# A change to a kernel

A Trainium2 kernel in Tile. Each change is traced through the code before it is run; then its result is given, and at the end why.

## The inputs

From the reference program:

~~~python
D_MODEL = 2048
BATCH = 1
SEQ = 512
DEPTH = 1
DEC_BATCH = 8
DEC_SEQ = 4
PAST_LEN = 1024
PAGE_SIZE = 128
N_BRANCH = 4
BRANCH_W = D_MODEL // N_BRANCH
CHUNK = 128
A_GROUPS = 4
A_GDIM = BRANCH_W // A_GROUPS
CONV_W = 31
H_C = 4
HD = BRANCH_W // H_C
Q_BLOCK = 128
FORGET_BIAS = 3.0
N_MEM = 256
H_M = 4
HD_M = BRANCH_W // H_M
IN_COLS = 12 * BRANCH_W + H_C + N_BRANCH * D_MODEL
ALPHA = (2 * DEPTH) ** 0.25
BETA = (8 * DEPTH) ** -0.25
LN_EPS = 1e-5
kernel_name = 'hybrid_gated_fox_gmlp_conv_step'
_first_inputs = setup_inputs
_narrow_inputs = setup_inputs
~~~

The reference program's inputs, by name, type and shape:

~~~text
x_prompt: float32 [1, 512, 2048]
x_sample: float32 [8, 4, 2048]
mem_prompt: float32 [1, 256, 2048]
cache_k: float32 [1, 80, 128, 4, 128]
cache_v: float32 [1, 80, 128, 4, 128]
cache_logf: float32 [1, 80, 128, 4]
cache_mem_k: float32 [1, 8, 256, 4, 128]
cache_mem_v: float32 [1, 8, 256, 4, 128]
state_conv: float32 [1, 8, 30, 512]
page_table: int32 [8, 8]
w_in: float32 [1, 2048, 14340]
w_mem_k: float32 [1, 2048, 512]
w_mem_v: float32 [1, 2048, 512]
ln_v_g: float32 [1, 512]
ln_v_b: float32 [1, 512]
w_s: float32 [1, 4, 128, 128]
b_s: float32 [1, 4, 128]
w_dw: float32 [1, 31, 512]
b_dw: float32 [1, 512]
ln_c_g: float32 [1, 512]
ln_c_b: float32 [1, 512]
w_pw: float32 [1, 512, 512]
b_pw: float32 [1, 512]
b_f: float32 [1, 4]
w_branch: float32 [1, 4, 512, 2048]
w_out: float32 [1, 2048, 2048]
ln_g: float32 [1, 2048]
ln_b: float32 [1, 2048]
~~~

## The kernel

This version passes the check below. Parts that the changes do not touch are left out, as marked.

~~~python
from contextlib import ExitStack
import concourse.bass as bass
import concourse.tile as tile
from concourse import mybir
from concourse._compat import with_exitstack
F32 = mybir.dt.float32
F32R = mybir.dt.float32r
I32 = mybir.dt.int32
AF = mybir.ActivationFunctionType
ALU = mybir.AluOpType
AX = mybir.AxisListType
D = 2048
BW = 512
KT = D // 128
HALF = 272
NB = 8
NPG = 8
EPS = 1e-5
ALPHA = 2.0 ** 0.25
QS = 128.0 ** -0.5
NEG = -1e30
U_A, V_A, G_A, A_B, B_B, G_B, Q_C, K_C, V_C, F_C = [i * BW for i in range(10)]
G_C = F_C + 4
Q_M = G_C + BW
G_M = Q_M + BW
GATE = G_M + BW
class Side:
    def __init__(self):
        self.q = ([], [])
        self.post = []
    def add(self, gen, chain):
        self.q[chain].append(gen)
        return gen
    def later(self, f):
        self.post.append(f)
    def flush(self):
        while self.post:
            self.post.pop(0)()
    def _run(self, c):
        try:
            return next(self.q[c][0])
        except StopIteration:
            self.q[c].pop(0)
    def step(self, n):
        n = list(n)
        for i in range(max(n)):
            for c in range(2):
                if i < n[c] and self.q[c] and self._run(c):
                    n[c] = 0
    def finish(self, *gens):
        for g in gens:
            for c in range(2):
                while g in self.q[c]:
                    self._run(c)
                    self.flush()
class Piece:
    def __init__(self, **kw):
        self.steps = (2, 1)
        self.after = None
        self.evac = None
        self.__dict__.update(kw)
@with_exitstack
def hybrid_step(ctx: ExitStack, tc: tile.TileContext, I, O):
    nc = tc.nc
    V, S, G, T, SP = nc.vector, nc.scalar, nc.gpsimd, nc.tensor, nc.sync
    const = ctx.enter_context(tc.tile_pool(name="const", bufs=1))
    big = ctx.enter_context(tc.tile_pool(name="big", bufs=1))
    acc_p = ctx.enter_context(tc.tile_pool(name="acc", bufs=4, space=bass.MemoryType.PSUM))
    ps_p = ctx.enter_context(tc.tile_pool(name="ps", bufs=4, space=bass.MemoryType.PSUM))
    cnt = [0]
    def nm(p):
        cnt[0] += 1
        return f"{p}{cnt[0]}"
    def slot(shape, dt=F32, n="slot"):
        return big.tile(shape, dt, tag="slot", bufs=17, name=nm(n))
    def kt_t(shape, dt=F32, n="kt"):
        return big.tile(shape, dt, tag="kt", bufs=3, name=nm(n))
    def s2(shape, dt=F32, n="s2"):
        return big.tile(shape, dt, tag="s2", bufs=4, name=nm(n))
    def st(shape, dt=F32, n="st"):
        return big.tile(shape, dt, tag="st", bufs=8, name=nm(n))
    def ps():
        return ps_p.tile([128, 512], F32, tag="ps", name=nm("ps"))
    def accb():
        return acc_p.tile([128, 512], F32, tag="acc", name=nm("acc"))
    def ct(shape, dt=F32, n="c"):
        return const.tile(shape, dt, name=nm(n))
    w_in = I["w_in"][0]
    w_branch = I["w_branch"][0]
    w_out = I["w_out"][0]
    xp = I["x_prompt"][0]
    xs = I["x_sample"].rearrange("b t c -> (b t) c")
    memp = I["mem_prompt"][0]
    ck = I["cache_k"][0].rearrange("n p h d -> (n p) (h d)")
    cv = I["cache_v"][0].rearrange("n p h d -> (n p) (h d)")
    clf = I["cache_logf"][0].rearrange("n p h -> n (p h)")
    cmk = I["cache_mem_k"][0]
    cmv = I["cache_mem_v"][0]
    side = Side()
    ident = ct([128, 128], n="ident")
    caus = ct([128, 128], n="caus")
    blku = ct([32, 32], n="blku")
    expd = ct([32, 128], n="expd")
    mnew = ct([128, 32], n="mnew")
    mhead = ct([128, 4], n="mhead")
    vsC = ct([64, 512], n="vsC")[32:64]
    ncr = ct([128, 256], F32R, n="ncr")
    nsel = ct([128, 2, 4], F32R, n="nsel")
    idx = big.tile([128, 64], I32, tag="ph", bufs=1, name="idx")
    stats = ct([128, 40], n="stats")
    bf8 = ct([8, 1], n="bf8")
    eps = ct([128, 1], n="eps")
    lf = ct([128, 5, 4], n="lf")
    cq = ct([128, 4, 4], n="cq")
    def tri(out, n, sign, op, fill):
        G.affine_select(out=out, in_=out, pattern=[[sign, n]], base=0, channel_multiplier=-sign,
                        compare_op=op, fill=fill)
    def consts_first():
        G.memset(ident, 0.0)
        G.affine_select(out=ident, in_=ident, pattern=[[-1, 128]], base=0, channel_multiplier=1,
                        compare_op=ALU.not_equal, fill=1.0)
    def consts_rest():
        pf = st([128, 1], n="pf")
        G.iota(pf, pattern=[[0, 1]], base=0, channel_multiplier=1, allow_small_or_imprecise_dtypes=True)
        G.dma_start(out=idx, in_=I["page_table"].rearrange("b g -> (b g)").partition_broadcast(128))
        V.tensor_scalar(out=idx, in0=idx, scalar1=128.0, scalar2=pf, op0=ALU.mult, op1=ALU.add)
        G.memset(eps, EPS)
        V.memset(bf8, 0.0)
        G.dma_start(out=bf8[0:4], in_=I["b_f"].rearrange("o h -> h o"))
        G.memset(caus, 0.0)
        tri(caus, 128, -1, ALU.is_ge, NEG)
        G.memset(blku, 1.0)
        tri(blku, 32, 1, ALU.is_ge, 0.0)
        G.affine_select(out=blku, in_=blku, pattern=[[-4, 8], [0, 4]], base=0, channel_multiplier=1,
                        compare_op=ALU.is_ge, fill=0.0)
        V.tensor_copy(out=expd.rearrange("p (h y) -> p h y", h=4), in_=blku.unsqueeze(1).to_broadcast([32, 4, 32]))
        V.tensor_reduce(out=mhead, in_=ident.rearrange("p (h y) -> p h y", h=4), axis=AX.X, op=ALU.add)
        V.memset(ncr.bitcast(F32), 0.0)
        V.memset(nsel.bitcast(F32), 0.0)
        for r in range(0, 128, 32):
            V.tensor_copy(out=nsel[r:r + 32, r // 64], in_=ident[r:r + 32, r:r + 4])
    def t_mnew():
        for _ in range(6):
            yield
        b = ps()
        T.transpose(b[:, 0:32], expd, ident[0:32, 0:32])
        V.tensor_scalar(out=mnew, in0=b[:, 0:32], scalar1=-1.0, scalar2=-NEG, op0=ALU.add, op1=ALU.mult)
        yield
    def t_cconv():
        w = s2([124, 128], n="wdwr")
        G.dma_start(out=w, in_=I["w_dw"][0].rearrange("j (c p) -> (j c) p", p=128))
        c = s2([16, 128], n="cstr")
        for i, k in enumerate(("b_dw", "ln_c_g", "ln_c_b", "b_pw")):
            G.dma_start(out=c[4 * i:4 * i + 4], in_=I[k].rearrange("o (c p) -> (o c) p", p=128))
        for _ in range(4):
            yield
        b = ps()
        T.transpose(b[:, 0:124], w, ident[0:124, 0:124])
        T.transpose(b[:, 128:144], c, ident[0:16, 0:16])
        t = big.tile([128, 140], F32, tag="ph", bufs=1, name="wdwc")
        V.tensor_copy(out=t[:, 0:124], in_=b[:, 0:124])
        V.tensor_copy(out=t[:, 124:140], in_=b[:, 128:144])
        B["wdw"] = t[:, 0:124].rearrange("p (j c) -> p j c", j=31)
        B["cst"] = t[:, 124:140]
        yield
    xhl = [None] * 4
    xraw = [None] * 4
    def x_load(kg):
        a = slot([128, 4, 512], n="xr")
        b = kt_t([16, 2, 512], n="xsr")
        SP.dma_start(out=a, in_=xp[:, kg * 512:(kg + 1) * 512].rearrange("(j p) c -> p j c", p=128))
        SP.dma_start(out=b, in_=xs[:, kg * 512:(kg + 1) * 512].rearrange("(j p) c -> p j c", p=16))
        xraw[kg] = (a, b)
    def split(hi, lo, src):
        S.activation(out=hi, in_=src, func=AF.Copy)
        V.tensor_tensor(out=lo, in0=src, in1=hi.bitcast(F32), op=ALU.subtract)
    def split_later(hi, lo, src):
        S.activation(out=hi, in_=src, func=AF.Copy)
        side.later(lambda: V.tensor_tensor(out=lo, in0=src, in1=hi.bitcast(F32), op=ALU.subtract))
    def x_make(kg):
        a, b = xraw[kg]
        h = slot([128, 4, 2, HALF], F32R, n="xh")
        l = slot([128, 4, 2, HALF], F32R, n="xl")
        for k in range(4):
            for hf in range(2):
                p = ps()
                for j in range(2):
                    T.transpose(p[:, j * 128:(j + 1) * 128], a[:, 2 * hf + j, k * 128:(k + 1) * 128], ident)
                T.transpose(p[:, 256:272], b[:, hf, k * 128:(k + 1) * 128], ident[0:16, 0:16])
                split(h[:, k, hf, :], l[:, k, hf, :], p[:, 0:HALF])
        xhl[kg] = (h, l)
    pieces = []
    def std_load(p):
        p.raw = big.tile([128, 4, 256], F32, tag="raw", bufs=3, name=nm("raw"))
        SP.dma_start(out=p.raw, in_=p.src.rearrange("(k p) c -> p k c", p=128))
    def std_conv(p):
        p.w = big.tile([128, 2, 4, 256], F32R, tag="whl", bufs=3, name=nm("whl"))
        split_later(p.w[:, 0], p.w[:, 1], p.raw)
    def std_mm(p):
        mv = p.mov()
        for c in range(2):
            side.step(p.steps)
            if p.first:
                p.st[c] = [accb() for _ in p.parts]
            for k in range(4):
                for wp, mp in ((0, 0), (0, 1), (1, 0)):
                    for i, (lo, hi) in enumerate(p.parts):
                        T.matmul(out=p.st[c][i][:, 0:hi - lo], lhsT=p.w[:, wp, k, c * 128:(c + 1) * 128],
                                 rhs=mv[mp][:, k, lo:hi],
                                 start=p.first and k == 0 and wp == 0 and mp == 0,
                                 stop=p.last and k == 3 and wp == 1)
            side.flush()
        if p.last:
            p.later = evac_col(p, 0)
    def evac_col(p, c):
        return [p.fn(c, i, p.st[c][i][:, 0:hi - lo]) for i, (lo, hi) in enumerate(p.parts)]
    def std_evac(p):
        for f in p.later + evac_col(p, 1):
            if f:
                f()
    def add_pair(src, movs, fn, done=None, parts=((0, HALF), (HALF, 2 * HALF)), steps=(2, 1), after=None):
        s = {}
        n = len(movs)
        for g in range(n):
            p = Piece(src=src[g * 512:(g + 1) * 512], mov=movs[g], first=g == 0, last=g == n - 1, st=s, fn=fn,
                      load=std_load, conv=std_conv, mm=std_mm, parts=parts, steps=steps)
            if after:
                p.after = after[g]
            if p.last:
                def ev(p=p):
                    std_evac(p)
                    if done:
                        done()
                p.evac = ev
            pieces.append(p)
    def flat(hl):
        return [t.rearrange("p k x y -> p k (x y)") for t in hl]
    xmov = [lambda kg=kg: flat(xhl[kg]) for kg in range(4)]
    def add_proj(col, fn, done=None, **kw):
        for m in range(2):
            add_pair(w_in[:, col + m * 256:col + (m + 1) * 256], xmov,
                     lambda c, hf, a, m=m: fn(2 * m + c, hf, a), done if m == 1 else None, **kw)
    def tcols(j):
        return j // 2, (j % 2) * 128
    B = {}
    def blk(n):
        B[n] = slot([128, 4, 2, HALF], n=n)
        return B[n]
    def lazy(n):
        return B[n] if n in B else blk(n)
    tasks = {}
    def ev_qc(c, hf, a):
        S.activation(out=lazy("qc")[:, c, hf, :], in_=a, func=AF.Copy, scale=QS)
    def ev_kc(c, hf, a):
        V.tensor_copy(out=lazy("kc")[:, c, hf, :], in_=a)
    def ev_vc(c, hf, a):
        S.activation(out=lazy("vcT")[:, c, hf, :], in_=a, func=AF.Copy)
    def tok_major(src, j, bank):
        n = 32 if j == 4 else 128
        if j == 4:
            sm = s2([128, 4, 32], n="sm")
            G.tensor_copy(out=sm.rearrange("p c (x y) -> p c x y", x=2), in_=src[:, :, :, 256:272])
        for c in range(4):
            if j == 4:
                i = sm[:, c, :]
            else:
                hf, o = tcols(j)
                i = src[:, c, hf, o:o + 128]
            T.transpose(bank[0:n, c * 128:(c + 1) * 128], i, ident)
    def t_kout():
        for j in range(5):
            n = 32 if j == 4 else 128
            b = ps()
            tok_major(B["kc"], j, b)
            s = s2([128, 512], n="ko")
            S.activation(out=s[0:n], in_=b[0:n], func=AF.Copy)
            SP.dma_start(out=O["ks"] if j == 4 else O["kp"][j * 128:(j + 1) * 128], in_=s[0:n])
            yield
    def t_vtok():
        B["vt"] = slot([128, 4, 512], n="vt")
        for j in range(5):
            n = 32 if j == 4 else 128
            b = ps()
            tok_major(B["vcT"], j, b)
            d = vsC if j == 4 else B["vt"][:, j, :]
            V.tensor_copy(out=d, in_=b[0:n])
            SP.dma_start(out=O["vs"] if j == 4 else O["vp"][j * 128:(j + 1) * 128], in_=d)
            yield
    def f_load(p):
        p.raw = big.tile([128, 16, 4], F32, tag="raw", bufs=3, name=nm("raw"))
        SP.dma_start(out=p.raw, in_=w_in[:, F_C:F_C + 4].rearrange("(k p) c -> p k c", p=128))
    def f_conv(p):
        p.w = big.tile([128, 16, 8], F32R, tag="whl", bufs=3, name=nm("whl"))
        split(p.w[:, :, 0:4], p.w[:, :, 4:8], p.raw)
    def f_mm(p):
        p.acc = [accb(), accb()]
        for kt in range(KT):
            for mp in range(2):
                for hf in range(2):
                    T.matmul(out=p.acc[hf][0:8, 0:HALF], lhsT=p.w[:, kt, :],
                             rhs=xhl[kt // 4][mp][:, kt % 4, hf, :], start=kt == 0 and mp == 0,
                             stop=kt == KT - 1 and mp == 1)
        side.flush()
    def f_evac(p):
        zf = kt_t([8, 2, HALF], n="zf")
        for hf in range(2):
            V.tensor_scalar(out=zf[:, hf, :], in0=p.acc[hf][0:8, 0:HALF], scalar1=bf8, scalar2=None, op0=ALU.add)
        tasks["f"] = side.add(t_f(zf), 1)
    def t_f(zf):
        zs = s2([8, 2, 16], n="zs")
        V.tensor_copy(out=zs, in_=zf[:, :, 256:272])
        yield
        b = ps()
        for j in range(4):
            hf, o = tcols(j)
            T.transpose(b[:, j * 8:j * 8 + 8], zf[:, hf, o:o + 128], ident[0:8, 0:8])
        T.transpose(b[0:32, 32:40], zs.rearrange("p x y -> p (x y)"), ident[0:8, 0:8])
        z, a, e, u, l, m = [st([128, 5, 4], n="f" + k) for k in "zaeulm"]
        V.memset(z, 0.0)
        for q, r in ((128, slice(0, 4)), (32, slice(4, 5))):
# ... lines 321 to 323 left out
        yield
        V.tensor_scalar(out=a, in0=z, scalar1=-1.0, scalar2=None, op0=ALU.mult)
        V.tensor_tensor(out=a, in0=a, in1=z, op=ALU.max)
        S.activation(out=e, in_=a, func=AF.Exp, scale=-1.0)
        V.tensor_scalar(out=u, in0=e, scalar1=1.0, scalar2=None, op0=ALU.add)
        S.activation(out=l, in_=u, func=AF.Ln)
        yield
        V.tensor_scalar(out=m, in0=u, scalar1=1.0, scalar2=None, op0=ALU.is_equal)
        V.tensor_scalar(out=a, in0=u, scalar1=-1.0, scalar2=None, op0=ALU.add)
        V.tensor_tensor(out=a, in0=a, in1=m, op=ALU.add)
        V.reciprocal(out=a, in_=a)
        V.tensor_tensor(out=l, in0=l, in1=a, op=ALU.mult)
        V.tensor_tensor(out=l, in0=l, in1=m, op=ALU.add)
        V.tensor_tensor(out=l, in0=l, in1=e, op=ALU.mult)
        V.tensor_scalar(out=z, in0=z, scalar1=0.0, scalar2=None, op0=ALU.min)
        V.tensor_tensor(out=lf, in0=z, in1=l, op=ALU.subtract)
        SP.dma_start(out=O["lfp"].rearrange("(j p) h -> p j h", p=128), in_=lf[:, 0:4, :])
        SP.dma_start(out=O["lfs"], in_=lf[0:32, 4, :])
        yield
        tt = s2([128, 256], n="tri")
# ... lines 344 to 348 left out
        T.matmul(out=b[:, 0:16], lhsT=tt[:, 0:128], rhs=lv, start=True, stop=True)
        T.matmul(out=b[:, 16:32], lhsT=tt[:, 128:256], rhs=lv, start=True, stop=True)
        tot = st([128, 4, 4], n="tot")
        V.tensor_copy(out=cq.rearrange("p j h -> p (j h)"), in_=b[:, 0:16])
        V.tensor_copy(out=tot.rearrange("p j h -> p (j h)"), in_=b[:, 16:32])
# ... lines 354 to 359 left out
        for j in range(4):
            T.transpose(b[0:4, j * 128:(j + 1) * 128], cq[:, j, :], ident)
        nt = s2([4, 512], n="nt")
        V.tensor_scalar(out=nt, in0=b[0:4], scalar1=-1.0, scalar2=None, op0=ALU.mult)
        for kh in range(2):
            ni = nt[:, kh * 256:(kh + 1) * 256]
            V.tensor_copy(out=ncr[64 * kh:64 * kh + 4], in_=ni)
            nh = kt_t([4, 256], F32R, n="nh")
            V.tensor_copy(out=nh, in_=ni)
            V.tensor_tensor(out=ncr[64 * kh + 32:64 * kh + 36], in0=ni, in1=nh.bitcast(F32), op=ALU.subtract)
        yield
    def softmax(P, groups=1):
        nmx = st([128, 2], n="nmx")
        rs = st([128, 2], n="rs")
        V.tensor_reduce(out=nmx[:, 0:groups], in_=P, axis=AX.X, op=ALU.max, negate=True)
        for g in range(groups):
            S.activation(out=P[:, g], in_=P[:, g], func=AF.Exp, bias=nmx[:, g:g + 1], accum_out=rs[:, g:g + 1])
        def scale():
            V.reciprocal(out=rs[:, 0:groups], in_=rs[:, 0:groups])
            for g in range(groups):
                V.tensor_scalar(out=P[:, g], in0=P[:, g], scalar1=rs[:, g:g + 1], scalar2=None, op0=ALU.mult)
        return scale
    def t_attn_c():
# ... lines 383 to 385 left out
        def st_s(h, qt):
# ... lines 387 to 390 left out
            for kh in range(2):
                w = min(n - kh * 256, 256)
                if w > 0:
                    bb = b[:, kh * 256:kh * 256 + w]
# ... lines 395 to 397 left out
            P = s2([128, 512], n="P")
            if qt:
                V.tensor_scalar(out=P[:, 0:n - 128], in0=b[:, 0:n - 128], scalar1=cq[:, qt, h:h + 1], scalar2=None,
                                op0=ALU.add)
            V.scalar_tensor_tensor(out=P[:, n - 128:n], in0=b[:, n - 128:n], scalar=cq[:, qt, h:h + 1], in1=caus,
                                   op0=ALU.add, op1=ALU.add)
            Ps[h, qt] = (P, softmax(P[:, 0:n].rearrange("p (g n) -> p g n", g=1)))
        def st_t(h, qt):
            n = (qt + 1) * 128
            P = Ps.pop((h, qt))[0]
            b = ps()
            for i in range(qt + 1):
                T.transpose(b[:, i * 128:(i + 1) * 128], P[:, i * 128:(i + 1) * 128], ident)
            PT = s2([128, 512], n="PT")
            S.activation(out=PT[:, 0:n], in_=b[:, 0:n], func=AF.Copy)
            PTs[h, qt] = PT
        def st_v(h, qt):
            hf, o = tcols(qt)
            PT = PTs.pop((h, qt))
            b = ps()
            for i in range(qt + 1):
                T.matmul(out=b[:, 0:128], lhsT=vt[:, i, h * 128:(h + 1) * 128], rhs=PT[:, i * 128:(i + 1) * 128],
                         start=i == 0, stop=i == qt)
            V.tensor_copy(out=q[:, h, hf, o:o + 128], in_=b[:, 0:128])
# ... lines 422 to 434 left out
    PGS = ((7, 6, 5, 4, 3, 2, 1, 0), (7, 6, 5, 4))
    def t_decode(q, npg, load_k, load_v, fox):
# ... lines 437 to 441 left out
        L = kt_t([128, tot], n="L")
# ... lines 443 to 452 left out
        def qk(kt, kc, b):
            if b == 0:
                bank[0] = ps()
            for h in range(4):
                T.matmul(out=bank[0][32 * h:32 * h + 32, 0:nk], lhsT=Qz[:, b * 128 + h * 32:b * 128 + h * 32 + 32],
                         rhs=kt[:, h, :], start=b == 0, stop=b == 7)
            if b == 7:
                V.tensor_copy(out=L[:, kc * nk:(kc + 1) * nk], in_=bank[0][:, 0:nk])
# ... lines 461 to 550 left out
        PT = slot([128, npg, 8, 32], n="PTs")
# ... lines 552 to 573 left out
        def final(g, Oa):
            b = ps()
            for h in range(4):
                T.matmul(out=b[:, h * 16:(h + 1) * 16], lhsT=Oa[:, h * 128:(h + 1) * 128],
                         rhs=ident.rearrange("p (b z) -> p b z", b=4)[:, :, 4 * h:4 * h + 4], start=True, stop=not fox)
                if fox:
                    T.matmul(out=b[:, h * 16:(h + 1) * 16], lhsT=vsC[:, h * 128:(h + 1) * 128],
                             rhs=PnT[:, h * 32 + 16 * g:h * 32 + 16 * g + 16], start=False, stop=True)
            V.tensor_copy(out=q[:, :, g, 256:272], in_=b[:, 0:64].rearrange("p (h x) -> p h x", h=4))
# ... lines 583 to 602 left out
    def gpage(dst, src, b, pg):
        j = b * NPG + pg
        G.indirect_dma_start(out=dst, out_offset=None, in_=src,
                             in_offset=bass.IndirectOffsetOnAxis(ap=idx[:, j:j + 1], axis=0))
    def gather_k(kc, b):
        t = slot([128, 4, 512], n="kr")
        for pg in range(4):
            gpage(t[:, pg], ck, b, kc * 4 + pg)
        return t
    def gather_v(g, pg):
        t = slot([128, 4, 512], n="vr")
        for j in range(4):
            gpage(t[:, j], cv, 4 * g + j, pg)
        return t
    def mload_k(kc, b):
        t = slot([128, 2, 512], n="mkr")
        SP.dma_start(out=t, in_=cmk[b].rearrange("(g p) h d -> p g (h d)", p=128))
        return t
    def mload_v(g, pg):
        t = slot([128, 4, 512], n="mvr")
        SP.dma_start(out=t, in_=cmv[4 * g:4 * g + 4, pg * 128:(pg + 1) * 128].rearrange("b p h d -> p b (h d)"))
        return t
    def ev_qm(c, hf, a):
        S.activation(out=lazy("qm")[:, c, hf, :], in_=a, func=AF.Copy, scale=QS)
    mem = {}
    def m_load(p):
        p.raw = big.tile([128, 2, 512], F32, tag="raw", bufs=3, name=nm("raw"))
        SP.dma_start(out=p.raw, in_=p.src.rearrange("(k p) c -> p k c", p=128))
        if p.wi == 0:
            if p.kp == 0:
                mem["ring"] = slot([128, 4, 2, 256], n="mr")
            t = mem["ring"][:, p.kp % 4]
            SP.dma_start(out=t, in_=memp[:, p.kp * 256:(p.kp + 1) * 256].rearrange("(j p) c -> p j c", p=128))
            mem["r", p.kp] = t
    def m_conv(p):
        p.w = big.tile([128, 2, 2, 512], F32R, tag="whl", bufs=3, name=nm("whl"))
# ... lines 639 to 684 left out
    def t_attn_m():
# ... lines 686 to 688 left out
        def st_s(h, hf):
            b = ps()
            for j in range(2):
                T.matmul(out=b[:, j * 256:(j + 1) * 256], lhsT=q[:, h, hf, j * 128:(j + 1) * 128],
                         rhs=mkv[:, h * 256:(h + 1) * 256], start=True, stop=True)
            P = s2([128, 512], n="P")
            V.tensor_copy(out=P, in_=b)
            Ps[h, hf] = (P, softmax(P.rearrange("p (g n) -> p g n", g=2), 2))
        def st_t(h, hf):
            P = Ps.pop((h, hf))[0]
            b = ps()
            for m in range(2):
                for j in range(2):
                    T.transpose(b[:, (2 * m + j) * 128:(2 * m + j + 1) * 128],
                                P[:, j * 256 + m * 128:j * 256 + (m + 1) * 128], ident)
            PT = s2([128, 512], n="PT")
            S.activation(out=PT, in_=b, func=AF.Copy)
            PTs[h, hf] = PT
        def st_v(h, hf):
            PT = PTs.pop((h, hf))
            b = ps()
            for m in range(2):
                T.matmul(out=b[:, 0:256], lhsT=mkv[:, 1024 + m * 512 + h * 128:1024 + m * 512 + (h + 1) * 128],
                         rhs=PT[:, m * 256:(m + 1) * 256], start=m == 0, stop=m == 1)
            V.tensor_copy(out=q[:, h, hf, 0:256], in_=b[:, 0:256])
# ... lines 714 to 726 left out
    def ev_gate(n, br, wait=()):
        tmp = {}
        def fn(c, hf, a):
            if br not in B:
                side.finish(*[tasks[t] for t in wait])
                B[br] = (slot([128, 4, 2, HALF], F32R, n="bh"), slot([128, 4, 2, HALF], F32R, n="bl"))
            if c % 2 == 0 and hf == 0:
# ... lines 734 to 737 left out
            def rest():
                V.tensor_tensor(out=sg, in0=sg, in1=B[n][:, c, hf, :], op=ALU.mult)
                split(B[br][0][:, c, hf, :], B[br][1][:, c, hf, :], sg)
            return rest
        return fn
    hacc = [None] * 4
    def add_gates(i, br, first, afters=None):
        for m in range(8):
            sgs = {}
            def ev_sig(c, hf, a, sgs=sgs):
                if not sgs:
                    sgs[0] = kt_t([128, 2, 2, HALF], n="gs")
                S.activation(out=sgs[0][:, c, hf, :], in_=a, func=AF.Sigmoid)
            def ev_prod(c, hf, a, sgs=sgs, m=m):
                mt = 2 * m + c
                if hacc[mt // 4] is None:
                    hacc[mt // 4] = slot([128, 4, 2, HALF], n="h")
                hd = hacc[mt // 4][:, mt % 4, hf, :]
                s = sgs[0][:, c, hf, :]
                if first:
                    V.tensor_tensor(out=hd, in0=a, in1=s, op=ALU.mult)
                else:
                    V.tensor_tensor(out=s, in0=a, in1=s, op=ALU.mult)
                    G.tensor_tensor(out=hd, in0=hd, in1=s, op=ALU.add)
# ... lines 762 to 764 left out
    def ev_va(c, hf, a):
        S.activation(out=lazy("va")[:, c, hf, :], in_=a, func=AF.Gelu_apprx_tanh)
    def ev_ua(c, hf, a):
        S.activation(out=lazy("ua")[:, c, hf, :], in_=a, func=AF.Gelu_apprx_tanh)
    def t_a():
# ... lines 770 to 774 left out
        SP.dma_start(out=cA[:, 512:1024], in_=I["b_s"].rearrange("o g t -> (o g t)").partition_broadcast(128))
        SP.dma_start(out=lng, in_=I["ln_v_g"][0].partition_broadcast(128))
        SP.dma_start(out=lnb, in_=I["ln_v_b"][0].partition_broadcast(128))
        wr = s2([128, 4, 128], n="wsr")
        SP.dma_start(out=wr, in_=I["w_s"][0].rearrange("g t s -> t g s"))
# ... lines 780 to 784 left out
        mv = stats[:, 30:40].rearrange("p (j s) -> p j s", j=5)
        V.memset(mv, 1.0)
        for j in range(5):
            n = 32 if j == 4 else 128
            b = ps()
            tok_major(B["va"], j, b)
            V.bn_stats(out=stt[0:n, j], in_=b[0:n])
            S.activation(out=vs if j == 4 else vt[:, j], in_=b[0:n], func=AF.Copy)
            V.bn_aggr(out=mv[0:n, j], in_=stt[0:n, j])
            yield
        rstd = st([128, 5], n="rstd")
        S.activation(out=rstd, in_=mv[:, :, 1], func=AF.Sqrt, bias=eps)
        V.reciprocal(out=rstd, in_=rstd)
        yield
        for j in (4, 0, 1, 2, 3):
            n = 32 if j == 4 else 128
            d = vs if j == 4 else vt[:, j]
            V.tensor_scalar(out=d, in0=d, scalar1=mv[0:n, j, 0:1], scalar2=rstd[0:n, j:j + 1], op0=ALU.subtract,
                            op1=ALU.mult)
            G.tensor_tensor(out=d, in0=d, in1=lng[0:n], op=ALU.mult)
            G.tensor_tensor(out=d, in0=d, in1=lnb[0:n], op=ALU.add)
            if j == 4:
                SP.dma_start(out=O["chv"], in_=vs)
            yield
        b = ps()
        for g in range(4):
            T.transpose(b[:, g * 128:(g + 1) * 128], wr[:, g], ident)
        V.tensor_copy(out=wsT, in_=b)
        yield
        rep = s2([128, 32], n="rep")
        V.tensor_copy(out=rep.rearrange("p (b t) -> p b t", b=8), in_=ident[:, 0:4].unsqueeze(1).to_broadcast([128, 8, 4]))
        b = ps()
        T.matmul(out=b[0:32, 0:512], lhsT=rep, rhs=wsT, start=True, stop=True)
        w4 = s2([32, 4, 4], n="w4")
        V.tensor_copy(out=w4, in_=b[0:32, 0:512].rearrange("p (g t) -> p g t", g=4)[:, :, 0:4])
# ... lines 820 to 822 left out
        yield
        while "ua_done" not in B:
            yield
        u = B["ua"]
# ... lines 827 to 841 left out
        V.tensor_tensor(out=t, in0=b[:, 0:128].rearrange("p (g b t) -> p g b t", g=4, b=8),
                        in1=bsb[:, :, 0:4].unsqueeze(2).to_broadcast([128, 4, 8, 4]), op=ALU.add)
        uv = u[:, :, :, 256:272]
        V.tensor_tensor(out=uv, in0=t.rearrange("p g (x b) t -> p g x (b t)", x=2), in1=uv, op=ALU.mult)
        yield
    def ev_ab(c, hf, a):
        S.activation(out=lazy("ab")[:, c, hf, :], in_=a, func=AF.Copy)
    def ev_bb(c, hf, a):
        if "hb" not in B:
            B["hb"] = slot([128, 4, 542], n="hb")
            V.memset(B["hb"][:, :, 0:30], 0.0)
            B["hs"] = kt_t([128, 4, 8, 34], n="hs")
        sg = s2([128, HALF], n="sb")
        S.activation(out=sg, in_=a, func=AF.Sigmoid)
        ab = B["ab"][:, c, hf, :]
        V.tensor_tensor(out=B["hb"][:, c, 30 + hf * 256:30 + (hf + 1) * 256], in0=ab[:, 0:256], in1=sg[:, 0:256],
                        op=ALU.mult)
        V.tensor_tensor(out=B["hs"][:, c, 4 * hf:4 * hf + 4, 30:34],
                        in0=ab[:, 256:272].rearrange("p (b t) -> p b t", b=4),
                        in1=sg[:, 256:272].rearrange("p (b t) -> p b t", b=4), op=ALU.mult)
    def t_b():
# ... lines 863 to 865 left out
        for g in range(2):
            r = s2([120, 512], n="scr")
            SP.dma_start(out=r, in_=sc[g * 120:(g + 1) * 120])
            b = ps()
            for c in range(4):
                T.transpose(b[:, c * 128:c * 128 + 120], r[:, c * 128:(c + 1) * 128], ident[0:120, 0:120])
            for c in range(4):
                V.tensor_copy(out=hs[:, c, 4 * g:4 * g + 4, 0:30],
# ... lines 874 to 876 left out
        for c in range(4):
            T.transpose(b[0:30, c * 128:(c + 1) * 128], hb[:, c, 512:542], ident)
        o = s2([30, 512], n="cvo")
        S.activation(out=o, in_=b[0:30], func=AF.Copy)
        SP.dma_start(out=O["cvp"], in_=o)
        yield
        for g in range(2):
            b = ps()
            hc = s2([128, 4, 120], n="hc")
            for c in range(4):
                G.tensor_copy(out=hc[:, c].rearrange("p (b i) -> p b i", b=4), in_=hs[:, c, 4 * g:4 * g + 4, 4:34])
                T.transpose(b[0:120, c * 128:(c + 1) * 128], hc[:, c], ident)
            o = s2([120, 512], n="cvo")
            S.activation(out=o, in_=b[0:120], func=AF.Copy)
            SP.dma_start(out=O["cvs"].rearrange("b i c -> (b i) c")[g * 120:(g + 1) * 120], in_=o)
            yield
        y = blk("yb")
        ys = s2([128, 4, 8, 4], n="ys")
        for t in range(4):
            tmp = kt_t([128, 4, 8, 31], n="cvt")
            G.tensor_tensor(out=tmp, in0=hs[:, :, :, t:t + 31],
                            in1=wdw.rearrange("p j c -> p c j").unsqueeze(2).to_broadcast([128, 4, 8, 31]), op=ALU.mult)
            V.tensor_reduce(out=ys[:, :, :, t], in_=tmp, axis=AX.X, op=ALU.add)
            yield
        for c in range(4):
            V.tensor_scalar(out=y[:, c, :, 256:272], in0=ys[:, c].rearrange("p (x b) t -> p x (b t)", x=2),
                            scalar1=cst[:, c:c + 1], scalar2=None, op0=ALU.add)
        yield
        for c in range(4):
            yv = y[:, c, :, 0:256]
            for j in range(31):
                hv = hb[:, c, j:j + 512].rearrange("p (x t) -> p x t", x=2)
                if j == 0:
                    V.tensor_scalar(out=yv, in0=hv, scalar1=wdw[:, 0, c:c + 1], scalar2=cst[:, c:c + 1], op0=ALU.mult,
                                    op1=ALU.add)
                else:
                    V.scalar_tensor_tensor(out=yv, in0=hv, scalar=wdw[:, j, c:c + 1], in1=yv, op0=ALU.mult,
                                           op1=ALU.add)
# ... lines 915 to 920 left out
        for hf in range(2):
            yv = y[:, :, hf, :]
            b = ps()
            for c in range(4):
                T.matmul(out=b[:, 0:HALF], lhsT=jn, rhs=y[:, c, hf, :], start=c == 0, stop=c == 3)
            V.tensor_tensor(out=yv, in0=yv, in1=b[:, 0:HALF].unsqueeze(1).to_broadcast([128, 4, HALF]),
                            op=ALU.subtract)
            sq = kt_t([128, 4, HALF], n="sq")
            S.activation(out=sq, in_=yv, func=AF.Square)
            yield
            b = ps()
            for c in range(4):
                T.matmul(out=b[:, 0:HALF], lhsT=jn, rhs=sq[:, c, :], start=c == 0, stop=c == 3)
            r = s2([128, HALF], n="rs")
            S.activation(out=r, in_=b[:, 0:HALF], func=AF.Sqrt, bias=eps)
            V.reciprocal(out=r, in_=r)
            rs.append(r)
            yield
        B["yhl"] = (slot([128, 4, 2, HALF], F32R, n="yh"), slot([128, 4, 2, HALF], F32R, n="yl"))
        for hf in range(2):
            yv = y[:, :, hf, :]
            G.tensor_tensor(out=yv, in0=yv, in1=rs[hf].unsqueeze(1).to_broadcast([128, 4, HALF]), op=ALU.mult)
            for c in range(4):
                z = y[:, c, hf, :]
                s = s2([128, HALF], n="ysg")
                S.activation(out=s, in_=z, func=AF.Sigmoid, scale=cst[:, 4 + c:5 + c], bias=cst[:, 8 + c:9 + c])
                V.tensor_scalar(out=z, in0=z, scalar1=cst[:, 4 + c:5 + c], scalar2=cst[:, 8 + c:9 + c], op0=ALU.mult,
                                op1=ALU.add)
                G.tensor_tensor(out=z, in0=z, in1=s, op=ALU.mult)
                split(B["yhl"][0][:, c, hf, :], B["yhl"][1][:, c, hf, :], z)
                yield
    def ev_gb(c, hf, a):
        sg = s2([128, HALF], n="sg")
        S.activation(out=sg, in_=a, func=AF.Sigmoid)
        V.tensor_tensor(out=lazy("gb")[:, c, hf, :], in0=a, in1=sg, op=ALU.mult)
    def ev_pw(c, hf, a):
        if "brB" not in B:
            B["brB"] = (slot([128, 4, 2, HALF], F32R, n="bh"), slot([128, 4, 2, HALF], F32R, n="bl"))
        o = s2([128, HALF], n="pw")
        V.scalar_tensor_tensor(out=o, in0=a, scalar=B["cst"][:, 12 + c:13 + c], in1=B["gb"][:, c, hf, :], op0=ALU.add,
                               op1=ALU.mult)
        split(B["brB"][0][:, c, hf, :], B["brB"][1][:, c, hf, :], o)
    hhl = [None] * 4
    OPARTS = ((0, 288), (288, 544))
    def h_split(i):
        def go():
            hhl[i] = (slot([128, 4, 544], F32R, n="hh"), slot([128, 4, 544], F32R, n="hl"))
            for lo, n, hf, o in ((0, HALF, 0, 0), (HALF, 16, 1, 256), (288, 256, 1, 0)):
                split(hhl[i][0][:, :, lo:lo + n], hhl[i][1][:, :, lo:lo + n], hacc[i][:, :, hf, o:o + n])
        return go
    hmov = [lambda i=i: hhl[i] for i in range(4)]
    fin = {}
    def fin_load(g):
        fin["x", g] = [slot([128, D], n="xa") for _ in range(3 - g)]
        for j in range(2):
            SP.dma_start(out=fin["x", g][j], in_=xp[(2 * g + j) * 128:(2 * g + j + 1) * 128])
        if g == 0:
            SP.dma_start(out=fin["x", g][2][0:32], in_=xs)
            fin["g"] = slot([128, D], n="lng")
            fin["b"] = slot([128, D], n="lnb")
            SP.dma_start(out=fin["g"], in_=I["ln_g"][0].partition_broadcast(128))
            SP.dma_start(out=fin["b"], in_=I["ln_b"][0].partition_broadcast(128))
            fin["st"] = slot([128, 3, 8, 6], n="fst")
    def ev_out(g):
        def fn(c, _, a):
            if c == 0:
                fin["y"] = kt_t([128, 2, 288], n="yT")
            S.activation(out=fin["y"][:, c, 0:a.shape[1]], in_=a, func=AF.Copy)
        return fn
    def done_out(g, m):
        def go():
            fin["t", g, m] = side.add(t_out(g, m, fin["y"]), 0)
        return go
    def t_out(g, m, y):
        for j in range(3 - g):
            n = 32 if j == 2 else 128
            b = ps()
            for c in range(2):
                T.transpose(b[0:n, c * 128:(c + 1) * 128], y[:, c, j * 128:j * 128 + n], ident)
            x = fin["x", g][j][0:n, m * 256:(m + 1) * 256]
            V.scalar_tensor_tensor(out=x, in0=x, scalar=ALPHA, in1=b[0:n, 0:256], op0=ALU.mult, op1=ALU.add)
            V.bn_stats(out=fin["st"][0:n, j, m], in_=x)
            yield
        if m == 7:
            fin["t", g] = side.add(t_ln(g), 1)
    def t_ln(g):
        js = (2, 0, 1) if g == 0 else (0, 1)
        par = {}
        for j in js:
            n = 32 if j == 2 else 128
            mv = st([128, 2], n="lmv")
            r = st([128, 2], n="lr")
            V.bn_aggr(out=mv[0:n], in_=fin["st"][0:n, j])
            S.activation(out=r[0:n, 0:1], in_=mv[0:n, 1:2], func=AF.Sqrt, bias=eps[0:n])
            par[j] = (n, mv, r)
        yield
        for j in js:
            n, mv, r = par[j]
            V.reciprocal(out=r[0:n, 0:1], in_=r[0:n, 0:1])
            V.scalar_tensor_tensor(out=r[0:n, 1:2], in0=mv[0:n, 0:1], scalar=-1.0, in1=r[0:n, 0:1], op0=ALU.mult,
                                   op1=ALU.mult)
        yield
        for j in js:
            n, mv, r = par[j]
            x = fin["x", g][j]
            for q in (3, 0, 1, 2):
                w = slice(q * 512, (q + 1) * 512)
                xq, lg, lb = x[0:n, w], fin["g"][0:n, w], fin["b"][0:n, w]
                if q == 3 and j < 2:
                    S.activation(out=xq, in_=xq, func=AF.Identity, scale=r[0:n, 0:1], bias=r[0:n, 1:2])
                    G.tensor_tensor(out=xq, in0=xq, in1=lg, op=ALU.mult)
                    G.tensor_tensor(out=xq, in0=xq, in1=lb, op=ALU.add)
                else:
                    V.scalar_tensor_tensor(out=xq, in0=xq, scalar=mv[0:n, 0:1], in1=lg, op0=ALU.subtract, op1=ALU.mult)
                    V.scalar_tensor_tensor(out=xq, in0=xq, scalar=r[0:n, 0:1], in1=lb, op0=ALU.mult, op1=ALU.add)
                yield
            if j == 2:
                SP.dma_start(out=O["ys"], in_=x[0:n])
            else:
                for w in (slice(0, 1024), slice(1024, 2048)):
                    SP.dma_start(out=O["yp"][(2 * g + j) * 128:(2 * g + j + 1) * 128, w], in_=x[:, w])
            yield
    def qc_done():
        tasks["dk"] = side.add(t_decode(B["qc"], NPG, gather_k, gather_v, True), 0)
    def kc_done():
        tasks["ko"] = side.add(t_kout(), 1)
    def vc_done():
        tasks["vt"] = side.add(t_vtok(), 1)
        tasks["ac"] = side.add(t_attn_c(), 1)
    def qm_done():
        tasks["dm"] = side.add(t_decode(B["qm"], 2, mload_k, mload_v, False), 0)
    add_proj(Q_C, ev_qc, qc_done)
    fp = Piece(load=f_load, conv=f_conv, mm=f_mm)
    fp.evac = lambda: f_evac(fp)
    pieces.append(fp)
    add_proj(K_C, ev_kc, kc_done)
    add_proj(V_C, ev_vc, vc_done)
    add_proj(Q_M, ev_qm)
    for kp in range(8):
        for wi, w in enumerate(("w_mem_k", "w_mem_v")):
            p = Piece(load=m_load, conv=m_conv, mm=m_mm, wi=wi, kp=kp, src=I[w][0][kp * 256:(kp + 1) * 256])
            if kp == 7:
                p.evac = lambda p=p: m_evac(p)
            pieces.append(p)
    marks = {"qm": len(pieces) - 16}
    add_proj(V_A, ev_va, lambda: tasks.__setitem__("a", side.add(t_a(), 1)))
    add_proj(U_A, ev_ua, lambda: B.__setitem__("ua_done", 1))
    add_proj(G_C, ev_gate("qc", "brC", ("dk", "ac")))
    add_gates(2, "brC", True)
    add_proj(G_M, ev_gate("qm", "brM", ("dm", "am")))
    add_gates(3, "brM", False)
    marks["conv"] = len(pieces)
    add_proj(A_B, ev_ab)
    add_proj(B_B, ev_bb, lambda: tasks.__setitem__("b", side.add(t_b(), 1)))
    add_proj(G_A, ev_gate("ua", "brA", ("a",)))
    add_gates(0, "brA", False)
    add_proj(G_B, ev_gb)
    marks["pw"] = len(pieces)
    for m in range(2):
        add_pair(I["w_pw"][0][:, m * 256:(m + 1) * 256], [lambda: flat(B["yhl"])],
                 lambda c, hf, a, m=m: ev_pw(2 * m + c, hf, a))
    add_gates(1, "brB", False, [h_split(0), h_split(1), h_split(2), None])
    marks["out"] = len(pieces)
    for g in range(2):
        for m in range(8):
            add_pair(w_out[:, m * 256:(m + 1) * 256], hmov, ev_out(g), done_out(g, m), parts=OPARTS[g:g + 1], steps=(1, 1))
    at = {
        marks["qm"]: qm_done,
        marks["conv"]: lambda: side.add(t_cconv(), 1),
        marks["pw"]: lambda: side.finish(tasks["b"]),
        marks["out"]: h_split(3),
        marks["out"] + 1: lambda: fin_load(0),
        marks["out"] + 28: lambda: fin_load(1),
    }
    with tc.manual_schedule():
        consts_first()
        x_load(0)
        pieces[0].load(pieces[0])
        x_load(1)
        pieces[1].load(pieces[1])
        x_load(2)
        pieces[2].load(pieces[2])
        x_make(0)
        pieces[0].conv(pieces[0])
        side.flush()
        x_load(3)
        consts_rest()
        tasks["mn"] = side.add(t_mnew(), 1)
        n = len(pieces)
        nload = 3
        nconv = 1
        for i, p in enumerate(pieces):
            if i and pieces[i - 1].evac:
                pieces[i - 1].evac()
            if i in at:
                at[i]()
            while nconv <= min(i + 2, n - 1):
                pieces[nconv].conv(pieces[nconv])
                nconv += 1
                while nload < min(nconv + 2, n):
                    pieces[nload].load(pieces[nload])
                    nload += 1
            if i < 4 and i:
                x_make(i)
            p.mm(p)
            if p.after:
                p.after()
        pieces[-1].evac()
        side.finish(*side.q[0])
        side.finish(*[g for q in side.q for g in list(q)])
_INS = ["x_prompt", "x_sample", "mem_prompt", "cache_k", "cache_v", "cache_logf", "cache_mem_k", "cache_mem_v",
        "state_conv", "page_table", "w_in", "w_mem_k", "w_mem_v", "ln_v_g", "ln_v_b", "w_s", "b_s", "w_dw", "b_dw",
        "ln_c_g", "ln_c_b", "w_pw", "b_pw", "b_f", "w_branch", "w_out", "ln_g", "ln_b"]
_OUTS = [(1, 512, 2048), (8, 4, 2048),
         (1, 1, 512, 4, 128), (1, 1, 512, 4, 128), (1, 1, 512, 4), (1, 1, 30, 512),
         (1, 1, 256, 4, 128), (1, 1, 256, 4, 128),
         (1, 8, 4, 4, 128), (1, 8, 4, 4, 128), (1, 8, 4, 4), (1, 8, 30, 512), (1, 8, 4, 512)]
def kernel(**inputs):
    import numpy as _np
    import concourse.bacc as _bacc
    import concourse.tile as _tile
    from concourse import mybir as _mybir
    from concourse.bass_utils import run_bass_kernel_spmd as _run
    nc = _bacc.Bacc("TRN2", target_bir_lowering=False, num_devices=1)
    arrays, ins, outs = {}, {}, []
    for name in _INS:
        a = _np.ascontiguousarray(inputs[name])
        arrays[f"in_{name}_dram"] = a
        ins[name] = nc.dram_tensor(f"in_{name}_dram", a.shape, _mybir.dt.from_np(a.dtype), kind="ExternalInput").ap()
    for i, shape in enumerate(_OUTS):
        outs.append(nc.dram_tensor(f"out_{i}_dram", shape, _mybir.dt.float32, kind="ExternalOutput").ap())
    o = {
        "yp": outs[0][0],
        "ys": outs[1].rearrange("b t c -> (b t) c"),
        "kp": outs[2][0, 0].rearrange("t h d -> t (h d)"),
        "vp": outs[3][0, 0].rearrange("t h d -> t (h d)"),
        "lfp": outs[4][0, 0],
        "cvp": outs[5][0, 0],
        "mkp": outs[6][0, 0].rearrange("t h d -> t (h d)"),
        "mvp": outs[7][0, 0].rearrange("t h d -> t (h d)"),
# ... lines 1161 to 1168 left out
    r = _run(nc, [arrays], core_ids=[0])
    return tuple(r.results[0][f"out_{i}_dram"] for i in range(len(_OUTS)))
~~~

## The check

Each version is built for the chip and then run in the instruction-level simulator with its race detector on. The run must end, and the outputs must be finite and agree with the reference within bounds. A version can fail by a data race, a semaphore race, a deadlock, NaN or inf, wrong values, a read of memory that it has not written, or a refusal by the build. The simulator fills memory that was never written with NaN and refuses most reads of bytes that still belong to an earlier tile. Tile gives a tile its slot at its first write; tiles of one tag take their slots in the order in which the code first writes them, while other ready work may be reordered; a deadlock over slots is found when the kernel is built. The race detector takes semaphore waits and drains, with what follows from them, as order. Queue order serves between TensorE's matmuls and transposes, except in the row-tile case below; on another engine it does not order a compute instruction's write after an earlier compute instruction's read, whatever the distance. It also counts as data races, when nothing orders them, two engines on one PSUM bank and 32-partition quadrant, reads included; two matmuls from different row tiles of one tiling mode into one bank and quadrant; and two Pool instructions in which different Q7 cores both read or both write the same 16 partitions, the cores being counted from each operand's start partition. A wait on an engine's compute instruction covers its earlier compute instructions. Most reads of SBUF or PSUM bytes last written under another tensor's name are refused, padding included.

## Change 1, to the kernel above

~~~diff
--- before.py
+++ after.py
@@ -123,7 +123,6 @@
         pf = st([128, 1], n="pf")
         G.iota(pf, pattern=[[0, 1]], base=0, channel_multiplier=1, allow_small_or_imprecise_dtypes=True)
         G.dma_start(out=idx, in_=I["page_table"].rearrange("b g -> (b g)").partition_broadcast(128))
-        V.tensor_scalar(out=idx, in0=idx, scalar1=128.0, scalar2=pf, op0=ALU.mult, op1=ALU.add)
         G.memset(eps, EPS)
         V.memset(bf8, 0.0)
         G.dma_start(out=bf8[0:4], in_=I["b_f"].rearrange("o h -> h o"))
@@ -136,6 +135,7 @@
         V.tensor_copy(out=expd.rearrange("p (h y) -> p h y", h=4), in_=blku.unsqueeze(1).to_broadcast([32, 4, 32]))
         V.tensor_reduce(out=mhead, in_=ident.rearrange("p (h y) -> p h y", h=4), axis=AX.X, op=ALU.add)
         V.memset(ncr.bitcast(F32), 0.0)
+        V.tensor_scalar(out=idx, in0=idx, scalar1=128.0, scalar2=pf, op0=ALU.mult, op1=ALU.add)
         V.memset(nsel.bitcast(F32), 0.0)
         for r in range(0, 128, 32):
             V.tensor_copy(out=nsel[r:r + 32, r // 64], in_=ident[r:r + 32, r:r + 4])
@@ -168,8 +168,11 @@
     def x_load(kg):
         a = slot([128, 4, 512], n="xr")
         b = kt_t([16, 2, 512], n="xsr")
-        SP.dma_start(out=a, in_=xp[:, kg * 512:(kg + 1) * 512].rearrange("(j p) c -> p j c", p=128))
-        SP.dma_start(out=b, in_=xs[:, kg * 512:(kg + 1) * 512].rearrange("(j p) c -> p j c", p=16))
+        S.dma_start(out=b, in_=xs[:, kg * 512:(kg + 1) * 512].rearrange("(j p) c -> p j c", p=16))
+        w = 512 if kg else 128
+        for o in range(0, 512, w):
+            SP.dma_start(out=a[:, :, o:o + w],
+                         in_=xp[:, kg * 512 + o:kg * 512 + o + w].rearrange("(j p) c -> p j c", p=128))
         xraw[kg] = (a, b)
     def split(hi, lo, src):
         S.activation(out=hi, in_=src, func=AF.Copy)
@@ -177,18 +180,17 @@
     def split_later(hi, lo, src):
         S.activation(out=hi, in_=src, func=AF.Copy)
         side.later(lambda: V.tensor_tensor(out=lo, in0=src, in1=hi.bitcast(F32), op=ALU.subtract))
-    def x_make(kg):
+    def x_make(kg, k):
         a, b = xraw[kg]
-        h = slot([128, 4, 2, HALF], F32R, n="xh")
-        l = slot([128, 4, 2, HALF], F32R, n="xl")
-        for k in range(4):
-            for hf in range(2):
-                p = ps()
-                for j in range(2):
-                    T.transpose(p[:, j * 128:(j + 1) * 128], a[:, 2 * hf + j, k * 128:(k + 1) * 128], ident)
-                T.transpose(p[:, 256:272], b[:, hf, k * 128:(k + 1) * 128], ident[0:16, 0:16])
-                split(h[:, k, hf, :], l[:, k, hf, :], p[:, 0:HALF])
-        xhl[kg] = (h, l)
+        if k == 0:
+            xhl[kg] = (slot([128, 4, 2, HALF], F32R, n="xh"), slot([128, 4, 2, HALF], F32R, n="xl"))
+        h, l = xhl[kg]
+        for hf in range(2):
+            p = ps()
+            for j in range(2):
+                T.transpose(p[:, j * 128:(j + 1) * 128], a[:, 2 * hf + j, k * 128:(k + 1) * 128], ident)
+            T.transpose(p[:, 256:272], b[:, hf, k * 128:(k + 1) * 128], ident[0:16, 0:16])
+            split(h[:, k, hf, :], l[:, k, hf, :], p[:, 0:HALF])
     pieces = []
     def std_load(p):
         p.raw = big.tile([128, 4, 256], F32, tag="raw", bufs=3, name=nm("raw"))
@@ -196,19 +198,20 @@
     def std_conv(p):
         p.w = big.tile([128, 2, 4, 256], F32R, tag="whl", bufs=3, name=nm("whl"))
         split_later(p.w[:, 0], p.w[:, 1], p.raw)
+    def mm_k(p, mv, c, k):
+        if p.first and k == 0:
+            p.st[c] = [accb() for _ in p.parts]
+        for wp, mp in ((0, 0), (0, 1), (1, 0)):
+            for i, (lo, hi) in enumerate(p.parts):
+                T.matmul(out=p.st[c][i][:, 0:hi - lo], lhsT=p.w[:, wp, k, c * 128:(c + 1) * 128],
+                         rhs=mv[mp][:, k, lo:hi], start=p.first and k == 0 and wp == 0 and mp == 0,
+                         stop=p.last and k == 3 and wp == 1)
     def std_mm(p):
         mv = p.mov()
         for c in range(2):
             side.step(p.steps)
-            if p.first:
-                p.st[c] = [accb() for _ in p.parts]
             for k in range(4):
-                for wp, mp in ((0, 0), (0, 1), (1, 0)):
-                    for i, (lo, hi) in enumerate(p.parts):
-                        T.matmul(out=p.st[c][i][:, 0:hi - lo], lhsT=p.w[:, wp, k, c * 128:(c + 1) * 128],
-                                 rhs=mv[mp][:, k, lo:hi],
-                                 start=p.first and k == 0 and wp == 0 and mp == 0,
-                                 stop=p.last and k == 3 and wp == 1)
+                mm_k(p, mv, c, k)
             side.flush()
         if p.last:
             p.later = evac_col(p, 0)
@@ -992,6 +995,7 @@
             fin["t", g, m] = side.add(t_out(g, m, fin["y"]), 0)
         return go
     def t_out(g, m, y):
+        yield 1
         for j in range(3 - g):
             n = 32 if j == 2 else 128
             b = ps()
@@ -1093,35 +1097,47 @@
         marks["out"] + 28: lambda: fin_load(1),
     }
     with tc.manual_schedule():
+        n = len(pieces)
+        nload, nconv = 0, 0
+        def load():
+            nonlocal nload
+            pieces[nload].load(pieces[nload])
+            nload += 1
+        def conv():
+            nonlocal nconv
+            pieces[nconv].conv(pieces[nconv])
+            nconv += 1
+            while nload < min(nconv + 2, n):
+                load()
         consts_first()
-        x_load(0)
-        pieces[0].load(pieces[0])
-        x_load(1)
-        pieces[1].load(pieces[1])
-        x_load(2)
-        pieces[2].load(pieces[2])
-        x_make(0)
-        pieces[0].conv(pieces[0])
+        for kg in range(3):
+            x_load(kg)
+            load()
+        seq = [(i, k) for i in range(4) for k in range(4)]
+        x_make(0, 0)
+        conv()
         side.flush()
         x_load(3)
-        consts_rest()
+        for j, (i, k) in enumerate(seq):
+            if j + 1 < len(seq):
+                x_make(*seq[j + 1])
+            if k == 1:
+                conv()
+            for c in range(2):
+                mm_k(pieces[i], pieces[i].mov(), c, k)
+            side.flush()
+            if j == 2:
+                consts_rest()
+        pieces[3].later = evac_col(pieces[3], 0)
         tasks["mn"] = side.add(t_mnew(), 1)
-        n = len(pieces)
-        nload = 3
-        nconv = 1
-        for i, p in enumerate(pieces):
+        for i in range(4, n):
+            p = pieces[i]
             if i and pieces[i - 1].evac:
                 pieces[i - 1].evac()
             if i in at:
                 at[i]()
             while nconv <= min(i + 2, n - 1):
-                pieces[nconv].conv(pieces[nconv])
-                nconv += 1
-                while nload < min(nconv + 2, n):
-                    pieces[nload].load(pieces[nload])
-                    nload += 1
-            if i < 4 and i:
-                x_make(i)
+                conv()
             p.mm(p)
             if p.after:
                 p.after()
~~~

### Trace

1. The diff, hunk by hunk.
 - `consts_rest`: the `V.tensor_scalar` on `idx` moves below the `ncr` memset. It touches `idx` (tag "ph") and `pf` (tag "st").
 - `x_load`: `b` (tag "kt") is now loaded by `S.dma_start`, ahead of `a`. For `kg` 0, `a` (tag "slot") arrives in four DMAs of 128 columns.
 - `x_make(kg, k)`: one k per call, with two `ps` tiles each. `xh` and `xl` are made at k 0.
 - `mm_k` is cut out of `std_mm`; it touches "acc" and "whl".
 - `t_out` starts with `yield 1`.
 - Main block: `load()` and `conv()` helpers; pieces 0 to 3 run in 16 interleaved steps; `x_load(3)` now follows `x_make(0, 0)`; `consts_rest` runs at j 2; the general loop starts at 4.

2. `idx`. Does the move lose an input? `pf` is the only "st" tile made in `consts_rest`, and its release needs all its accessors, the moved read included, so it stays live. The DMA into `idx` is an earlier write of the same tile, so Tile adds the wait. The first gather is created by `t_decode`, which `qc_done` adds after pieces 0 to 7. Closed.

3. The column split of `a`. With w = 128, o takes 0, 128, 256 and 384, covering all 512 columns. `x_make(0, k)` reads columns k*128 to (k+1)*128, one written chunk. For `kg` 1 to 3, w is 512 and one DMA covers everything. The shapes are [128, 4, w] on both sides. A plain load on the ACT queue is HWDGE and legal. Closed.

4. `mm_k` arithmetic. For piece 0 at k 0, c 0 and c 1 each take two accumulators, 4 of 4 "acc" slots. `start` holds only for the first piece, k 0, wp 0, mp 0. `stop` holds at piece 3, k 3, wp 1. The two columns and two halves are four separate banks, so interleaving c inside k does not let one group's start clear another's bits. `pieces[3].later` is set before `pieces[3].evac` runs at i = 4. Closed.

5. "raw" and "whl", three slots each. `conv()` for piece 0 leaves nconv 1 and nload 3, so nothing loads. At j 1, conv 1 loads raw 3 into raw 0's slot; the low half of piece 0 was issued by `side.flush()` before the loop. At j 9, conv 3 takes whl 0's slot, whose matmuls ended at j 3. At j 13, conv 4 takes whl 1's slot, whose matmuls ended at j 7. At i = 4, conv 5 and conv 6 reuse the slots of pieces 2 and 3, both finished. Every reuse follows the old tile's last reader.

6. "slot", 17 buffers. The order is xr0, xr1, xr2, xh0, xl0, xr3, then xh and xl for 1, 2 and 3. That makes 12 tiles, so none waits.

7. "kt", `bufs=3`. The calls `x_load(0)`, `x_load(1)` and `x_load(2)` write xsr0, xsr1 and xsr2 and fill all three slots. `x_load(3)` writes xsr3, the fourth, which needs xsr0's slot. In the old code a full `x_make(0)` came first, so all 8 reads of xsr0 preceded the load. Now only `x_make(0, 0)` precedes it, giving 2 reads. The reads `b[:, hf, k * 128:(k + 1) * 128]` for k 1, 2 and 3 come from `x_make(*seq[j + 1])` at j 0, 1 and 2, after `x_load(3)` in the code. Is xsr3 then written before xsr0 can be released?

8. The release needs all accessors of xsr0, the last being the transpose in `x_make(0, 3)`. The write waiting for it is `S.dma_start(out=b, ...)`. The Trainium skill's DMA page says a DMA's semaphore wait happens on the issuing sequencer before dispatch, so in code order the ACT queue stands at this instruction. Can TensorE reach `x_make(0, 3)` meanwhile?

9. "ps" has 4 slots.
 - `x_make(0, 0)` takes ps 1 and 2; its `S.activation` calls precede the DMA, so both are freed.
 - `x_make(0, 1)` takes ps 3 and 4; the `S.activation` in its `split` is behind the DMA on ACT.
 - `x_make(0, 2)` takes ps 5 and 6 in the slots of 1 and 2.
 - `x_make(0, 3)` needs the slots of ps 3 and 4, which are read by the activations stuck behind the DMA.

 TensorE also meets `mm_k` for k 1 between those, which reads `xh[:, 1]`, written by the same stuck activations. So the DMA waits for `x_make(0, 3)`, which waits for ACT, which waits for the DMA. This is a cycle.

10. Could reordering open it? If ACT were free to run the later splits before the DMA, xsr0 would be released. The block is under `tc.manual_schedule()`, and `Side` places every instruction by hand; read as code order, the slot request precedes the releasing reads and nothing opens the cycle. Some doubt stays. Even with the DMA on another queue, an in-order slot request would find three live tiles.

11. `t_out`. `yield 1` makes `_run` return 1, which sets `n[c] = 0` for that step. A g 0 task then needs 5 resumes, and the 4 pieces of the next pair give 8 steps. The `yT` tile, in a tag of 3, is read before two further tiles displace it. Closed.

12. `consts_rest` at j 2. Its products `eps`, `bf8`, `caus`, `ncr`, `mnew` and `mhead` are used by side tasks and evacuations from piece 4 on; `t_mnew` is added after the loop. `ident` comes from `consts_first`. Closed. The omitted lines (`t_f`, `t_decode` and others) do not bear on the start-up sequence.

13. Weighing. Arithmetic, flags and the other tags close. The early `x_load(3)` does not: the fourth "kt" tile is asked for while three are live and the first still has six reads to come, and its write sits on ACT ahead of the work those reads need. The expected failure is a deadlock over slots found at build, before any value is computed. The only way out is reordering past the hand-written order.

Verdict before the run: it deadlocks (chance of passing: 14 in 100).

### Result

The version deadlocked.

~~~text
DeadlockException: Deadlock detected!
Tile xsr30_127 (needed by I-128, InstDMACopy from kernel.py::171) is waiting for a slot of tag 'kt' of pool 'big' (bufs=3); all of that tag's slots are held by xsr16_89, xsr19_98, xsr22_104.
Tile raw53_297 (needed by I-298, InstDMACopy from kernel.py::197) is waiting for a slot of tag 'raw' of pool 'big' (bufs=3); all of that tag's slots are held by raw20_101, raw23_107, raw40_172.
If the tiles on a line above must be live at the same time, raise bufs= for their tag or give some of them another tag.
  line 1183, in kernel: with _tile.TileContext(nc) as tc:
~~~

## Trying a fix

Steps 7 to 9 found this fault: xsr30_127 is the fourth "kt" tile, and xsr16_89, xsr19_98 and xsr22_104 hold bufs=3. The raw53_297 line follows from it: conv 1's ACT read of raw20_101 is queued behind the DMA. The load must follow `x_make(0, 3)`.

~~~diff
--- before.py
+++ after.py
@@ -1118,5 +1118,4 @@
         conv()
         side.flush()
-        x_load(3)
         for j, (i, k) in enumerate(seq):
             if j + 1 < len(seq):
@@ -1128,4 +1127,5 @@
             side.flush()
             if j == 2:
+                x_load(3)
                 consts_rest()
         pieces[3].later = evac_col(pieces[3], 0)
~~~

At j 2 the call `x_make(0, 3)` has been issued, so all eight reads of xsr0 and the ACT copies that free their "ps" slots precede the DMA. `x_make(3, 0)` comes only at j 11, so the data is requested in time. No tile or byte is added, and "raw" and "whl" turn over with their readers already issued. The remaining risk is a second fault that the build error hid, in `t_out` or left-out lines; it looks small. Chance of passing: 88 in 100.

The patched version passed the check.

The run confirms that moving `x_load(3)` behind `x_make(0, 3)` cures the fault for the check; the patched version was not run on a chip. The patch gives up the early request for xr3. Moving only `b`'s load would keep it. "The load must follow" is too strong: the run shows one order that passes. "With their readers already issued" is false for piece 5's "raw" tile: piece 8's load precedes its deferred low half.

## Why change 1 failed

The deciding rule is the message's: a tag's new tile cannot be written while all of its slots are held, and here the holders' release needs ACT work that stands behind the waiting write. In the first kernel a full `x_make(0)` preceded `x_load(3)`, so every read of the first "kt" tile was already written, and the request stood on SP, not on ACT.

On a chip. The build stops while the instructions are being ordered, so no program exists and nothing reaches a chip.

The trace in hindsight. The forecast was right. Steps 7 to 9 decided it, and those steps hold. The message settles step 10's doubt about reordering. Step 5's last sentence is false: at i = 4, conv 5 and conv 6 run with no `side.flush()` between them, so the load of piece 8 is written before the deferred low-half read of piece 5's "raw" tile, whose slot it takes; the patched version keeps this order on SP and passes. Three slips change nothing: in step 10 `Side` places only the side tasks and the deferred low halves, not every instruction, in step 11 it is the third further tile that displaces `yT` from a tag of 3, and in step 12 `mnew` is written by `t_mnew`, not by `consts_rest`. Step 10's "Even with the DMA on another queue, an in-order slot request would find three live tiles" is no proof of a deadlock: raw40_172, created after I-128, holds a slot, so work on other queues went past the blocked request, and that variant is not run. Step 5 did not foresee the second message line, about raw53_297.

To carry over. When a change splits a loop or moves a load so that a tile's reads come after a later request for its tag, recount the tag's live tiles at each following request, and check whether the waiting write sits on an engine whose later work those reads need.
